# A change to a kernel

A Trainium2 kernel in raw Bass. Each change is traced through the code before it is run; then its result is given, and at the end why.

## The inputs

From the reference program:

~~~python
D_MODEL = 1024
BATCH = 1
SEQ = 512
DEPTH = 1
CHUNK = 64
N_META = 16
Q_BLOCK = 128
HEAD_DIM = 64
ROPE_DIM = HEAD_DIM // 4
ROPE_THETA = 500000.0
SB_HEADS = 8
DSA_HEADS = 8
KV_LATENT = 128
NOPE_DIM = HEAD_DIM - ROPE_DIM
IDX_HEADS = 8
IDX_DIM = 64
TOPK_MAX = 256
N_GROUPS = 4
EXP_PER_GROUP = 8
N_EXPERTS = N_GROUPS * EXP_PER_GROUP
TOP_E = 2
D_EXPERT = 512
EXPERT_BLOCK = 128
NORM_EPS = 1e-6
SB_W = SB_HEADS * HEAD_DIM
DSA_W = DSA_HEADS * HEAD_DIM
SPLITS = (SB_W, SB_W, SB_W, DSA_W, KV_LATENT, ROPE_DIM, IDX_HEADS * IDX_DIM, IDX_DIM, IDX_HEADS, D_MODEL, D_MODEL)
IN_WIDTH = 3 * SB_W + DSA_W + KV_LATENT + ROPE_DIM + IDX_HEADS * IDX_DIM + IDX_DIM + IDX_HEADS + 2 * D_MODEL
D_MIX = D_MODEL
CONV_CH = D_MIX // 2
CONV_GROUPS = 8
CONV_K = 3
N_HEADS = 8
N_KV_HEADS = 2
ATTN_WIDTH = N_HEADS * HEAD_DIM
KV_WIDTH = N_KV_HEADS * HEAD_DIM
IN_WIDTH_2 = 3 * CONV_CH + ATTN_WIDTH + 2 * KV_WIDTH
WINDOW = 128
BLOCK = 128
N_BUCKETS = 32
MAX_DISTANCE = 128
def setup_inputs(seed=0):
    out = dict(first_inputs(seed))
    for name, value in second_inputs(seed + 1).items():
        if name != "x":
            out[name + "_2"] = value
    return out
def setup_inputs(seed=0):
    import zlib
    import numpy as np
    out = dict(_drawn_inputs(seed))
    spreads = {}
    factors = {'b_group': 2.943,
     'b_router': 2.982,
     'q_norm_g_2': 4.786,
     'k_norm_g_2': 4.656,
     'sinks_2': 200.0}
    for name, (base, spread) in spreads.items():
        noise = np.random.default_rng([zlib.crc32(name.encode()), seed]).standard_normal(out[name].shape)
        drawn = base * np.exp(spread * noise) if base else spread * noise
        out[name] = jnp.asarray(drawn.astype(out[name].dtype))
    for name, factor in factors.items():
        out[name] = (out[name] * factor).astype(out[name].dtype)
    return out
~~~

## The kernel

This version passes the check below. Parts that the changes do not touch are left out, as marked.

~~~python
import numpy as np
import concourse.bass as bass
from concourse import mybir
from concourse.alu_op_type import AluOpType as ALU
from contextlib import ExitStack
from functools import partial
F32 = mybir.dt.float32
F32R = mybir.dt.float32r
U32 = mybir.dt.uint32
I32 = mybir.dt.int32
ACT = mybir.ActivationFunctionType
AX = mybir.AxisListType.X
T = 512
META = 16
TK = T + META
EPS = 1e-6
class Steps:
    def __init__(self, sem, by):
        self.sem, self.by, self.n, self.at, self.total = sem, by, 0, {}, None
# ... lines 20 to 28 left out
    def __getitem__(self, name):
        name = name if isinstance(name, tuple) else (name,)
        return self.sem, 1 if self.total is None else self.at[name]
    def now(self):
        return self.sem, self.n
    def end(self):
        return self.sem, 1 if self.total is None else self.total
    def restart(self):
        self.total, self.n = self.n, 0
class Counted:
    def then_inc(self, sem, value):
        return self
    def __call__(self, *args, **kw):
        return self
class Engine:
    def __init__(self, eng, counting):
        self.eng, self.counting, self.seen = eng, counting, {}
    def wait_ge(self, sem, value):
        if value > self.seen.get(id(sem), 0):
            self.seen[id(sem)] = value
            if not self.counting:
                self.eng.wait_ge(sem, value)
    def of(self, method):
        return Counted() if self.counting else method
# ... lines 53 to 63 left out
class Vector(Engine):
    def __init__(self, eng, counting):
# ... lines 66 to 71 left out
        self.match_replace = self.of(eng.match_replace)
        self.tensor_tensor_scan = self.of(eng.tensor_tensor_scan)
        self.tensor_tensor_reduce = self.of(eng.tensor_tensor_reduce)
        self.transpose = self.of(eng.transpose)
class Pool(Engine):
    def __init__(self, eng, counting):
# ... lines 78 to 84 stand in the diff
        super().__init__(eng, counting)
        self.dma_start = self.of(eng.dma_start)
ARENA = 53200
RING = 4096
O_TEMP = 16384
O_XT = 40960
O_CST = 45184
O_WORK = 47360
C_ID, C_ONE, C_NEG, C_TRI, C_UP, C_TRIM, C_SEL, C_M8, C_BLK, C_IOTA, C_SWAP = (
    0, 128, 256, 384, 512, 640, 768, 1008, 1016, 1144, 1272)
C_N = 1400
V_MIX, V_FFN, V_FIN, V_N1, V_N2, V_BADA, V_COND, V_CONV, V_CG, V_AG, V_QG, V_KG = (
    0, 8, 16, 24, 32, 40, 88, 96, 108, 112, 116, 117)
V_N = 118
# ... lines 99 to 101 left out
class Stage:
    def __init__(self, counter, name, engines):
        has = engines.split()
        self.pe = counter(name + "_pe") if "pe" in has else None
        self.ac = counter(name + "_act") if "ac" in has else None
        self.dv = counter(name + "_dve") if "dv" in has else None
        self.po = counter(name + "_pool") if "po" in has else None
    def all(self):
        return [x for x in (self.pe, self.ac, self.dv, self.po) if x is not None]
# ... lines 111 to 113 left out
def build(nc, A, ctx):
    with nc.sbuf_tensor("arena", [128, ARENA], F32) as AR:
        pass
    PS = ctx.enter_context(nc.psum_tensor("psum", [128, 8, 512], F32))
    counters = []
    def counter(name, by=1):
        counters.append(Steps(ctx.enter_context(nc.semaphore(name)), by))
        return counters[-1]
    def dma_counter(name):
        return counter("d_" + name, 16)
    names = {}
    def alias(off, words):
        if (off, words) not in names:
            with ExitStack() as before:
                if off:
                    before.enter_context(nc.sbuf_tensor(f"before_{off}_{words}", [128, off], F32))
                with nc.sbuf_tensor(f"rounded_{off}_{words}", [128, words], F32R) as r:
                    names[off, words] = r
        return names[off, words]
    def parts(tensor, a):
        return tensor[:, :].rearrange("p (s a b) -> p s a b", s=2, a=a)
    def at(off, n):
        return AR[:, off:off + n]
    def at3(off, a, b):
        return AR[:, off:off + a * b].rearrange("p (a b) -> p a b", a=a)
    def wait_all(eng, *stages):
        for stage in stages:
            for made in stage.all():
                eng.wait_ge(*made.end())
    XT = at3(O_XT, 8, TK)
    CST = at(O_CST, C_N)
    VEC = at(O_CST + C_N, V_N)
    SMALL = O_CST + C_N + V_N
    assert SMALL <= O_WORK
    IDENT = CST[:, C_ID:C_ID + 128]
    ONE = CST[:, C_ONE:C_ONE + 128]
# ... lines 150 to 154 left out
    MOD = at(SMALL, 48)
    SC8 = at(SMALL + 140, 8)
    assert SMALL + 148 <= O_WORK
    OW = O_WORK
# ... lines 159 to 162 left out
    KA = at3(o, 4, TK); o += 4 * TK
    QA = at3(o, 4, T); o += 4 * T
    VA = at3(o, 4, T); o += 4 * T
    QLAT = at3(o, 8, T); o_qlat = o; o += 8 * T
    QI = at3(o, 4, T); o_qi = o; o += 4 * T
    KI = at(o, TK); o += TK
# ... lines 169 to 173 left out
    WI = at3(o, 4, 8); o += 32
# ... lines 175 to 181 left out
    YA = at3(o, 4, T); o += 4 * T
    assert o <= O_XT, o
# ... lines 184 to 192 stand in the diff
    T2 = at(OW + 4 * TK, TK)
    QBN = at3(o_qlat, 4, T)
    ZERO = at(o_kmb + 3584, 512)
    assert o_kmb + 4096 <= O_XT
    CAP = 64
    NX = (1024 - 32) // CAP
    ROWS = 32 * CAP + NX * CAP
# ... lines 200 to 207 stand in the diff
        sp.dma_start(out=at(off, src.shape[1] if len(src.shape) == 2 else 4096), in_=src).then_inc(*ring[slot](*name))
    FULL, XONLY = halves(TK), [(0, T)]
    def inputs_sp(sp):
        sp.dma_start(out=MT, in_=A["metaT"]).then_inc(*d_gain())
        sp.dma_start(out=VEC, in_=A["vec"]).then_inc(*d_gain())
        xt = A["xT"].rearrange("(k p) t -> p k t", p=128)
        for i in range(4):
            sp.dma_start(out=XT[:, 2 * i:2 * i + 2, META:TK], in_=xt[:, 2 * i:2 * i + 2, :]).then_inc(*d_columns[i]("x", i))
        sp.dma_start(out=CST, in_=A["cst"]).then_inc(*d_in())
        for p in (0, 1):
            fetch(sp, p, p * RING, A["wp1"][p], "wp1", p)
        sp.dma_start(out=COS, in_=A["cos"]).then_inc(*d_tab())
        sp.dma_start(out=SIN, in_=A["sin"]).then_inc(*d_tab())
        sp.dma_start(out=WUK, in_=A["wukT"]).then_inc(*d_tab())
        sp.dma_start(out=WUV, in_=A["wuv"]).then_inc(*d_tab())
# ... lines 223 to 226 left out
        sp.dma_start(out=ybt[0:128 * n0, :].rearrange("(n p) c -> p n c", p=128),
                     in_=ZERO.unsqueeze(1).to_broadcast([128, n0, 512])).then_inc(*d_zero())
# ... lines 229 to 231 left out
        sp.dma_start(out=xb.rearrange("r (a c) -> (r a) c", a=2)[0:128 * nz, :].rearrange("(n p) c -> p n c", p=128),
                     in_=ZERO.unsqueeze(1).to_broadcast([128, nz, 512])).then_inc(*d_zero())
# ... lines 234 to 238 left out
    N1 = Stage(counter, "norm1", "pe ac dv po")
# ... lines 240 to 243 left out
    def norm1_pe(pe):
        pe.wait_ge(*d_in.end())
        for k in range(8):
            pe.wait_ge(*(N1.dv if k % 2 else N1.ac)["square", k])
            for i, (a, w) in enumerate(FULL):
                pe.matmul(PS[:, 5 + i, 0:w], ONE, SQ[:, k, a:a + w], k == 0, k == 7).then_inc(*N1.pe("sum", k, i))
    def norm1_ac(ac):
# ... lines 251 to 253 left out
        ac.activation(SC8, VEC[:, V_COND:V_COND + 8], ACT.Silu).then_inc(*N1.ac("cond"))
        ac.wait_ge(*N1.po["meta"])
        for k in (0, 2, 4, 6):
            ac.wait_ge(*d_columns[k // 2]["x", k // 2])
            ac.activation(SQ[:, k, :], XT[:, k, :], ACT.Square).then_inc(*N1.ac("square", k))
        for k in range(8):
            ac.activation(u_part(k, 0), XT[:, k, :], ACT.Copy, scale=gain(k)).then_inc(*N1.ac("upper", k))
        ac.wait_ge(*d_in.end())
    def norm1_dv(dv):
        gain = vec_gain(V_MIX)
        dv.wait_ge(*N1.po["meta"])
        for k in (1, 3, 5, 7):
            dv.wait_ge(*d_columns[k // 2]["x", k // 2])
            dv.tensor_tensor(SQ[:, k, :], XT[:, k, :], XT[:, k, :], ALU.mult).then_inc(*N1.dv("square", k))
        for k in range(8):
            dv.wait_ge(*N1.ac["upper", k])
# ... lines 270 to 272 left out
    def mean_dv(dv):
        dv.wait_ge(*N1.pe["sum", 7, 1])
        for i, (a, w) in enumerate(FULL):
            dv.tensor_scalar(RN[:, a:a + w], PS[:, 5 + i, 0:w], 1.0 / 1024, EPS, ALU.mult, ALU.add).then_inc(
                *(N1.dv("mean") if i else N1.dv()))
        dv.wait_ge(*N1.ac["root"])
        dv.reciprocal(RN, RN).then_inc(*N1.dv("scale"))
        dv.wait_ge(*N1.dv["scale"])
    def normed_dv(dv, k):
        dv.scalar_tensor_tensor(UT[:, k, :], XT[:, k, :], vec_gain(V_MIX)(k), RN, ALU.mult, ALU.mult).then_inc(*N1.dv("out", k))
# ... lines 283 to 305 stand in the diff
    RK = at(2 * RING + 3 * 2112 + T, TK)
    assert 2 * RING + 3 * 2112 + T + 2 * TK <= 4 * RING
    def ring2(p):
        return at3((p % 2) * RING, 8, 512)
    def proj_raw(j):
# ... lines 311 to 313 left out
        if j == 16:
            return at3(RING, 8, 136)[:, :, 0:128], ring[1]["wp1s"]
        return ring2(0)[:, :, 128 * (j - 17):128 * (j - 17) + 128], ring[0]["wp1", 5]
    def proj_sp(sp):
        def mod_pieces(a, b):
            for n in range(a, b):
# ... lines 320 to 350 stand in the diff
        for h in range(8):
            p0 = 64 * (h % 2) + 48
            sp.dma_start(out=QI[p0:p0 + 16, h // 2, :], in_=RI[16 * h:16 * h + 16, :]).then_inc(*d_rot())
        sp.dma_start(out=KI[48:64, :], in_=RK[0:16, :]).then_inc(*d_rot())
# ... lines 355 to 368 stand in the diff
            claim(*range(b, b + len(hs)))
            w = parts(WSP1[j % 3], 8)
            for i, (a, n) in enumerate(hs):
                for k in range(8):
                    pe.wait_ge(*N1.dv["lower", k])
# ... lines 374 to 377 left out
            ins.then_inc(*P.pe("chunk", j))
            if j in MOD_AT:
                mod_columns(MOD_AT[j])
        bank[5] = bank[6] = N1.dv["mean"]
# ... lines 382 to 387 left out
        pe.wait_ge(*ring[0]["wp1", 2])
        w = ring2(2)
        pe.wait_ge(*N1.dv["out", 7])
        for j in range(4):
            claim(VA_BANK[j])
            for k in range(8):
# ... lines 394 to 407 stand in the diff
            bank[QB_BANK[j]] = P.dv["qbn", j]
        def swapped(x, name, bs, m, hs, src):
            pe.wait_ge(*x)
            claim(*bs)
            for i, (a, n) in enumerate(hs):
                ins = pe.matmul(PS[0:m, bs[i], 0:n], SWAP[:, 48:64] if m == 16 else SWAP, src[:, a:a + n], True, True)
            ins.then_inc(*P.pe(name))
            for b in bs:
                bank[b] = P.dv[name[:2], "read"]
        project(12, 0, XONLY, META)
        bank[0] = P.dv["rb raw"]
        project(13, 4, FULL, 0)
        bank[4] = bank[5] = P.dv["kr raw"]
        swapped(P.dv["rb raw"], "rb swapped", [1], 128, XONLY, RB)
        project(14, 2, FULL, 0)
        bank[2] = bank[3] = P.dv["ckt"]
# ... lines 424 to 430 stand in the diff
            ins = pe.transpose(PS[:, 0, 128 * i:128 * i + 128], CKT[:, 128 * i:128 * i + 128], IDENT)
        ins.then_inc(*P.pe("ckv", 0))
        bank[0] = P.dv["ckv", 0]
        pe.transpose(PS[0:16, 1, 0:128], CKT[:, 512:528], IDENT).then_inc(*P.pe("ckv", 1))
        bank[1] = P.dv["ckv", 1]
        project(16, 6, XONLY, META)
        bank[6] = P.dv["ri raw"]
# ... lines 438 to 442 left out
        bank[2] = bank[3] = P.dv["rk", "read"]
        claim(0)
        w = at3(RING, 8, 136)
        for i in range(4):
            for k in range(8):
                ins = pe.matmul(PS[:, 0, 8 * i:8 * i + 8], UT[:, k, META + 128 * i:META + 128 * i + 128], w[:, k, 128:136],
# ... lines 449 to 455 stand in the diff
                scores_of(pe, 0)
            project(17 + j, 3 + j, XONLY, META)
            bank[3 + j] = P.dv["qi", j]
        claim(7)
        pe.wait_ge(*S.po["kmb"])
# ... lines 461 to 464 left out
        for x, h in enumerate(LATENT):
            p0 = 64 * (h % 2)
            claim(3 + x % 4)
            pe.matmul(PS[:, 3 + x % 4, :], WUK[p0:p0 + 48, h // 2, :], QBN[p0:p0 + 48, h // 2, :], True, True).then_inc(
# ... lines 469 to 473 left out
    def proj_ac(ac):
        made = [0]
        def ahead(j):
            while made[0] < min(j + 3, CHUNKS):
                i = made[0]
                made[0] += 1
                raw, there = proj_raw(i)
                ac.wait_ge(*there)
# ... lines 482 to 496 stand in the diff
            weights_ac(ac, 0, kt)
        ac.wait_ge(*S.pe["meta"])
        softplus(ac, PS[:, 7, :], EM, "meta soft")
        for x in (0, 2, 4, 6):
            h = LATENT[x]
            ac.wait_ge(*P.pe["qlat", h if h > 3 else 3])
# ... lines 503 to 509 stand in the diff
                i = made[0]
                made[0] += 1
                raw, there = proj_raw(i)
# ... lines 513 to 515 left out
                dv.tensor_tensor(v[:, 1], raw, v[:, 0].bitcast(F32), ALU.subtract).then_inc(*P.dv("split", i))
        def pair(x):
            return x.rearrange("p (a b) -> p a b", a=2)
        def rotate(name, a, b, m, n, base, out):
            nb = len(b.shape) - 1
            dv.wait_ge(*P.dv.now())
            dv.wait_ge(*P.pe[name + " swapped"])
            co, si, t1, t2, ou = (x[0:m, y:y + n] for x, y in ((COS, base), (SIN, base), (T1, 0), (T2, 0), (out, 0)))
            if nb == 2:
                co, si, t1, t2, ou = (pair(x) for x in (co, si, t1, t2, ou))
            dv.tensor_tensor(t1, a, co, ALU.mult).then_inc(*P.dv())
            dv.tensor_tensor(t2, b, si, ALU.mult).then_inc(*P.dv(name, "read"))
# ... lines 528 to 549 stand in the diff
            ahead(j)
            dv.wait_ge(*P.pe["chunk", j])
# ... lines 552 to 569 stand in the diff
        dv.tensor_tensor(VM.rearrange("p (h d) -> p h d", h=8), PS[:, 2, :].rearrange("p (h d) -> p h d", h=8),
                         CST[:, C_M8:C_M8 + 8].unsqueeze(2).to_broadcast([128, 8, 64]), ALU.mult).then_inc(*P.dv("vm"))
        for j in range(4):
# ... lines 573 to 584 stand in the diff
        rotate("rb", RB, PS[:, 1, :], 128, T, META, RB)
# ... lines 586 to 592 stand in the diff
        dv.tensor_tensor(pair(KI), PS[:, 4:6, 0:264], pair(RN), ALU.mult).then_inc(*P.dv("kin"))
        dv.wait_ge(*P.pe["ckv", 0])
        dv.tensor_copy(CKV[:, 0:4, :], PS[:, 0, :].rearrange("p (a b) -> p a b", a=4)).then_inc(*P.dv("ckv", 0))
# ... lines 596 to 614 stand in the diff
                    weights_dv(dv, 0, kt)
# ... lines 616 to 620 left out
        for x in (1, 3, 5, 7):
            h = LATENT[x]
            dv.wait_ge(*P.pe["qlat", h if h > 3 else 3])
# ... lines 624 to 629 stand in the diff
        for h in range(8):
# ... lines 631 to 640 stand in the diff
    OFF = [0, 512, 896, 1152]
    def by_tile(off):
        return [at(off + OFF[kt], NQ[kt]) for kt in range(4)]
    EX = [by_tile(OW + 2560 * i) for i in range(2)]
    PT = [by_tile(OW + 2560 * i + 1280) for i in range(2)]
    EM = EX[1][0]
# ... lines 647 to 661 left out
    def gate_upper(ac, i):
        if i > 2:
            ac.wait_ge(*D.pe["gate", i - 3])
        ac.wait_ge(*ring[(i // 4) % 2]["gates", i // 4])
        for half in range(2):
            ac.activation(GATE_HI[i % 3][half], gate_raw(i, half), ACT.Copy).then_inc(*D.ac("upper", i, half))
# ... lines 668 to 671 left out
                *D.po("lower", i, half))
# ... lines 673 to 691 stand in the diff
        wait_all(sp, P)
        wait_all(sp, S)
    def stick_pe(pe):
        bank = [None] * 8
        def claim(*bs):
            for b in bs:
                if bank[b] is not None:
                    pe.wait_ge(*bank[b])
        def scores(h):
# ... lines 701 to 707 stand in the diff
                scores(h + 1)
            halves_of = (PTH[i], PTL[i])
            for kt in (3, 2, 1, 0):
                pe.wait_ge(*S.dv["lower", h, kt])
                for x in range(2):
                    ins = pe.matmul(region(h, kt, 128 * kt), TRIR, halves_of[x][kt], False, kt == 3 and x == 1)
# ... lines 714 to 717 left out
                for x in AFTER[kt]:
                    bank[3 * i + x % 3 if x < 3 else 3 * i + 1] = S.ac["a", h, x]
            sel = SELR[:, 112 - 16 * h:240 - 16 * h]
# ... lines 721 to 723 left out
            ins.then_inc(*S.pe("sel", h))
# ... lines 725 to 742 stand in the diff
            pe.matmul(PS[:, j, :], VM2[:, 128 * j:128 * j + 128], PM, True, True).then_inc(*S.pe("meta y", j))
        wait_all(pe, S)
    def softplus(ac, z, e, *name):
        ac.activation(e, z, ACT.Abs).then_inc(*S.ac())
        ac.wait_ge(*S.ac.now())
        ac.activation(e, e, ACT.Exp, scale=-1.0).then_inc(*S.ac())
        ac.wait_ge(*S.ac.now())
        ac.activation(e, e, ACT.Ln, bias=1.0).then_inc(*S.ac(*name))
    def weights_ac(ac, h, kt):
# ... lines 752 to 757 left out
        if kt == 3:
            ac.wait_ge(*S.dv["keep", h, 1])
        softplus(ac, region(h, kt, 128 * kt), EX[h % 2][kt], "soft", h, kt)
    def stick_ac(ac):
        for h in range(8):
            for m, kt in enumerate((3, 2, 1, 0)):
# ... lines 764 to 766 left out
                for x in AFTER[kt]:
                    ac.activation(EX[h % 2][x], region(h, x, 128 * x), ACT.Exp).then_inc(*S.ac("a", h, x))
            if h < 7:
                weights_ac(ac, h + 1, 3)
            if h < 4:
                ac.activation(U_HI[h], UT[:, 2 * h:2 * h + 2, META:TK], ACT.Copy).then_inc(*S.ac("u", h))
        ac.wait_ge(*d_zero.end())
        gate_upper(ac, 0)
# ... lines 775 to 795 stand in the diff
            dv.wait_ge(*S.pe["sel", h - 2])
        dv.wait_ge(*S.ac["soft", h, kt])
# ... lines 798 to 804 stand in the diff
    def stick_dv(dv):
        for h in range(8):
            if h < 7:
                for kt in range(4):
# ... lines 809 to 818 stand in the diff
                dv.tensor_tensor(U_LO[y], UT[:, 2 * y:2 * y + 2, META:TK],
                                 U_HI[y].bitcast(F32), ALU.subtract).then_inc(*S.dv("u", y))
# ... lines 821 to 847 stand in the diff
    d_x2 = dma_counter("x_again")
# ... lines 849 to 866 left out
    def sparse_sp(sp):
# ... lines 868 to 873 left out
        sp.dma_start(out=XT[:, :, META:TK], in_=A["xT"].rearrange("(k p) t -> p k t", p=128)).then_inc(*d_x2())
        wait_all(sp, D)
    def sparse_pe(pe):
        bank = [None] * 8
        made = [0]
        def claim(*bs):
            for b in bs:
                if bank[b] is not None:
                    pe.wait_ge(*bank[b])
# ... lines 883 to 894 left out
        def index(n):
            nk, np_, w = keys_of(n)
            for h in range(8):
                j, p0, b = h // 2, 64 * (h % 2), 2 * (h % 2)
# ... lines 899 to 949 left out
        for h in range(8):
            j, p0 = h // 2, 64 * (h % 2)
            if h % 2 == 0:
                claim(j)
            pe.matmul(PS[p0:p0 + 64, j, :], WUV[:, h, :], OLAT[:, h, :], True, True).then_inc(*D.pe("y", h))
        wait_all(pe, D)
    def sparse_ac(ac):
        made = [0]
        def gate():
# ... lines 959 to 961 left out
            ac.activation(GAB[:, 2 * (GATES[i] % 8) + GATES[i] // 8, :], PS[:, 7, :], ACT.Copy).then_inc(*D.ac("gate", i))
# ... lines 963 to 978 left out
        before = None
        for n in range(4):
            nk, _, _ = keys_of(n)
# ... lines 982 to 984 left out
            for g in range(2):
# ... lines 986 to 990 left out
                for k in range(n + 2):
# ... lines 992 to 995 left out
                    ac.activation(PTR[0:m, k, :], PS[0:m, 4 + k % 2, :], ACT.Copy).then_inc(*D.ac("pt", n, g, k))
# ... lines 997 to 1006 left out
    def sparse_dv(dv):
        def view(n, x):
            nk, np_, _ = keys_of(n)
# ... lines 1010 to 1022 left out
        def best(n):
            nk, _, _ = keys_of(n)
# ... lines 1025 to 1040 left out
        for _ in best(0):
            pass
        before = None
# ... lines 1044 to 1075 left out
    def sparse_po(po):
        made = [1]
# ... lines 1078 to 1122 left out
        sp.dma_start(out=WGR[:, :, 0:36], in_=A["wgr"].rearrange("p (k e) -> p k e", k=8)).then_inc(*d_rt())
        sp.dma_start(out=BGR, in_=A["bgr"]).then_inc(*d_rt())
        sp.dma_start(out=SNK, in_=A["snk"]).then_inc(*d_rt())
        sp.dma_start(out=RB8[0:32, :], in_=A["relb"]).then_inc(*d_rt())
        sp.dma_start(out=HOT[0:32, :], in_=A["hot"]).then_inc(*d_rt())
        sp.dma_start(out=GFF, in_=A["gffn"]).then_inc(*d_rt())
# ... lines 1129 to 1177 left out
    def up_ac(ac):
        made = [0]
        def ahead(j):
            while made[0] < min(j + 4, 16):
                i = made[0]
                made[0] += 1
                raw, there, kk = up_raw(i)
# ... lines 1185 to 1210 left out
    def up_dv(dv):
        made = [0]
        def ahead(j):
            while made[0] < min(j + 4, 16):
                i = made[0]
                made[0] += 1
                raw, there, kk = up_raw(i)
# ... lines 1218 to 1318 left out
        sp.dma_start(out=at(off, 4096), in_=A[MATS[i % 3]][i // 3].rearrange(ROWS_IN[i % 3], p=128)).then_inc(
            *ring[s]("expert", i))
# ... lines 1321 to 1367 left out
    def route_ac(ac):
# ... lines 1369 to 1373 left out
        for n in range(4):
            b = (4, 0, 6, 4)[n]
            ac.wait_ge(*R.pe["token", n])
            ac.activation(UTOK[:, n, :].rearrange("p (a b) -> p a b", a=2), PS[:, b:b + 2, :], ACT.Copy,
                          scale=RN4[:, n:n + 1]).then_inc(*R.ac("token", n))
# ... lines 1379 to 1468 left out
        dv.tensor_copy(ROW.bitcast(U32), RF.rearrange("p i n -> p n i")).then_inc(*R.dv("row"))
# ... lines 1470 to 1517 left out
        for kt in range(4):
# ... lines 1519 to 1787 left out
        sp.dma_start(out=rs, in_=RSC).then_inc(*d_bias("rs"))
# ... lines 1789 to 1881 left out
    def final_dv(dv, ahead):
# ... lines 1883 to 1890 left out
        sums = PS[:, 0, 0:8].rearrange("p (n s) -> p s n", s=2)
# ... lines 1892 to 1930 left out
    def splits_ac(ac):
        made = [0]
        def ahead(j):
            while made[0] < min(j, 26):
                i = made[0]
                made[0] += 1
                raw, there = mix_raw(i)
# ... lines 1938 to 1942 left out
    def splits_dv(dv):
        made = [0]
        def ahead(j):
            while made[0] < min(j, 26):
                i = made[0]
                made[0] += 1
                raw, there = mix_raw(i)
# ... lines 1950 to 1959 left out
    def mix_pe(pe):
        final_pe(pe)
        before = [None] * 8
        def claim(b):
            if before[b] is not None:
                pe.wait_ge(*before[b])
# ... lines 1966 to 2016 left out
        def turned(n):
            kc0, _ = width(n)
# ... lines 2019 to 2029 left out
        def values(n):
            kc0, _ = width(n)
# ... lines 2032 to 2088 left out
        before[3] = F.dv["score", 3]
# ... lines 2090 to 2097 left out
        before[0], before[1], before[2], before[6] = F.dv["mean", 3], F.dv["normed", 3], F.dv["normed", 3], F.ac["y square", 3]
# ... lines 2099 to 2116 left out
    def mix_ac(ac):
# ... lines 2118 to 2133 left out
        def exponentials(n):
            kc0, _ = width(n)
# ... lines 2136 to 2141 left out
        def turned(n):
            kc0, _ = width(n)
# ... lines 2144 to 2211 left out
    def mix_dv(dv):
# ... lines 2213 to 2250 left out
        def turned(n):
            kc0, _ = width(n)
# ... lines 2253 to 2345 left out
    hs = nc.dram_tensor("hs", [128, 8, 512], F32, kind="Internal").ap()
    DT, SMALL_T = 320, 64
# ... lines 2348 to 2364 left out
    PX = at3(o, 8, 16); o += 128
    PI = [at3(o + 128 * i, 8, 16) for i in range(4)]; o += 512
    NA, NW = at(o, 512), at(o + 512, 512); o += 1024
    IAB = [at(o + 128 * i, 128) for i in range(2)]; o += 256
# ... lines 2369 to 2373 left out
    IDX = at(o, 128); o += 128
    IDXT = at(o, 128); o += 128
# ... lines 2376 to 2413 left out
        sp.dma_start(out=KEYS, in_=A["keysT"]).then_inc(*d_keys())
# ... lines 2415 to 2417 left out
        sp.dma_start(out=xs, in_=X).then_inc(*d_xs("xs"))
        sp.dma_start(out=hs, in_=H2).then_inc(*d_xs("hs"))
# ... lines 2420 to 2428 left out
        sp.dma_start(out=es[:, 0:6 * DT], in_=at(RING + 2048, 6 * DT)).then_inc(*d_es())
        sp.wait_ge(*Y.ac["out", 7])
        sp.dma_start(out=es[:, 6 * DT:8 * DT], in_=at(0, 2 * DT)).then_inc(*d_es())
# ... lines 2432 to 2508 left out
    def keys_dv(dv):
        def own():
            dv.wait_ge(*K.dv.now())
        def sums(h):
            va, vb = SV[:, :, 2 * h, :], SV[:, :, 2 * h + 1, :]
            own()
            dv.tensor_tensor(CU[:, :, 0:16], va[:, :, 0:1].to_broadcast([128, 4, 16]), vb, ALU.add).then_inc(*K.dv())
            for a0, a1, w, c in ((1, 4, 8, 16), (4, 8, 4, 40)):
                m = a1 - a0
                dv.tensor_tensor(CU[:, :, c:c + m * w].rearrange("p n (a b) -> p n a b", a=m),
                                 va[:, :, a0:a1].unsqueeze(3).to_broadcast([128, 4, m, w]),
                                 vb[:, :, 0:w].unsqueeze(2).to_broadcast([128, 4, m, w]), ALU.add).then_inc(*K.dv())
            dv.tensor_tensor(CU[:, :, 56:64], va[:, :, 8:16], vb[:, :, 0:1].to_broadcast([128, 4, 8]), ALU.add).then_inc(*K.dv())
            return [(CU[:, n, :], CV[:, n, :], TV[:, n, h, :], TI[:, n, h, :]) for n in range(4)]
# ... lines 2523 to 2586 left out
    early = [o]; o += 2 * DT
# ... lines 2588 to 2604 left out
    ROWS_OF = [at(x, 1024) for x in [o, o + 1024] + rows]
# ... lines 2606 to 2630 left out
    def gather_pe(pe):
        def turn(n):
# ... lines 2633 to 2635 left out
            for s in range(3 if n < 3 else 0):
                src = IAB[s] if s < 2 else PX.rearrange("p h k -> p (h k)")
# ... lines 2638 to 2643 left out
        for m in range(3):
            for x4 in range(QUADS_OF[m]):
# ... lines 2646 to 2655 left out
                n, step = chosen_in(q4)
                if step == TURN:
                    turn(n)
    def gather_ac(ac):
# ... lines 2660 to 2677 left out
        for m in range(3):
            for x4 in range(QUADS_OF[m]):
# ... lines 2680 to 2692 left out
                n, step = chosen_in(q4)
# ... lines 2694 to 2700 left out
    def gather_dv(dv):
# ... lines 2702 to 2799 left out
        for _ in choice(0):
# ... lines 2801 to 2803 left out
        for m in range(3):
            for x4 in range(QUADS_OF[m]):
# ... lines 2806 to 2808 left out
                n, step = chosen_in(q4)
# ... lines 2810 to 2819 left out
    def gather_po(po):
# ... lines 2821 to 2835 left out
        for m in range(3):
            for x4 in range(QUADS_OF[m]):
# ... lines 2838 to 2840 left out
                n, step = chosen_in(q4)
# ... lines 2842 to 2852 left out
    FEW, REST, ROUNDS = SMALL_T, 128, 32
# ... lines 2854 to 2862 left out
    ROWS_IN_TURN = []
# ... lines 2864 to 2879 left out
        sp.dma_start(out=at(RAW[c % 3], 2048), in_=A["uT" if kind == "u" else "v"][4 * g + a // 2]).then_inc(*ring[c % 3]("raw", c))
    def g_piece(sp, p):
        sp.dma_start(out=at(GSL[p % 2], 4 * DT), in_=gd[:, p].rearrange("p t r -> p (t r)")).then_inc(*ring[3 + p % 2]("g", p))
    def g_slice(g, a):
        return at(GSL[a // 4], 4 * DT).rearrange("p (t r) -> p t r", r=4)[:, :, a % 4]
    def dense_sp(sp):
# ... lines 2886 to 2896 left out
        sp.dma_start(out=H2R, in_=hs[:, :, 0:DT]).then_inc(*d_hl("h"))
# ... lines 2898 to 2914 left out
        sp.dma_start(out=at(FB, 8 * DT), in_=es).then_inc(*d_first())
# ... lines 2916 to 2921 left out
        sp.dma_start(out=H2S, in_=hs[:, :, DT:512]).then_inc(*d_hrest("rest"))
        sp.dma_start(out=X, in_=xs).then_inc(*d_xl("x"))
        def piece(c):
# ... lines 2925 to 2950 left out
    def dense_po(po):
# ... lines 2952 to 2956 left out
        for i, (kind, k, c) in enumerate(ROWS_IN_TURN):
            if i < len(ROWS_OF) and QUARTER_OF[i]:
                po.wait_ge(*d_gd[0][QUARTER_OF[i]]["g", 2])
            if i >= len(ROWS_OF):
                was, before, _ = ROWS_IN_TURN[i - len(ROWS_OF)]
                po.wait_ge(*(E.pe["round", before] if was == "round" else E.dv[was, before]))
            if kind == "dot":
                src, column = A["u_rows"], IDX[:, k:k + 1]
            elif kind == "few dot":
                src, column = A["u_rows"], IDX2[:, k:k + 1]
            elif kind == "sum":
                src, column = A["v_rows"], IDX2[:, k:k + 1]
            else:
                src, column = A["v_rows"], IDXT[:, 32 * c + k:32 * c + k + 1]
# ... lines 2971 to 3108 left out
    def dense_dv(dv):
# ... lines 3110 to 3133 left out
        for j, (kind, g, a) in enumerate(UNITS):
# ... lines 3135 to 3156 left out
            for k in DOTS.get(j, []):
                row, there = rows_of("dot", k, 0)
# ... lines 3159 to 3161 left out
            for k in FEW_DOTS.get(j, []):
                row, there = rows_of("few dot", k, 0)
# ... lines 3164 to 3166 left out
            for k in SUMS.get(j, []):
                row, there = rows_of("sum", k, 0)
# ... lines 3169 to 3234 left out
def layout(i):
# ... lines 3236 to 3244 left out
    QA, KA, VA, QB, CK, KRP, QI, KI, WI, GA, GB = 0, 512, 1024, 1536, 2048, 2176, 2192, 2704, 2768, 2776, 3800
# ... lines 3246 to 3294 left out
    o["wada"] = tiles(a["w_ada_2"][0], 512)
# ... lines 3296 to 3327 left out
~~~

## The check

Each version is built for the chip and then run in the instruction-level simulator with its race detector on. The run must end, and the outputs must be finite and agree with the reference within bounds. A version can fail by a data race, a semaphore race, a deadlock, NaN or inf, wrong values, a read of memory that it has not written, or a refusal by the build. The simulator fills memory that was never written with NaN and refuses most reads of bytes that still belong to an earlier tile.

## Change 1, to the kernel above

~~~diff
--- before.py
+++ after.py
@@ -78,7 +78,6 @@
         super().__init__(eng, counting)
         self.memset, self.tensor_copy = self.of(eng.memset), self.of(eng.tensor_copy)
         self.tensor_scalar, self.tensor_tensor = self.of(eng.tensor_scalar), self.of(eng.tensor_tensor)
-        self.affine_select = self.of(eng.affine_select)
         self.dma_start, self.indirect_dma_start = self.of(eng.dma_start), self.of(eng.indirect_dma_start)
 class Sync(Engine):
     def __init__(self, eng, counting):
@@ -184,9 +183,9 @@
     SQ = at3(O_TEMP + 8 * TK, 8, TK)
     RN = at(2 * RING + 3 * 2112 + T + TK, TK)
     MT = at3(OW + 3 * TK, 8, META)
-    EARLY = 10
-    MOD_SUM = [at(o_qi + 512 * i, 512) for i in range(2)]
-    MOD_ROW = [at(x, 512) for x in (o_qi + 1024, o_qi + 1536, OW, OW + 5 * TK)]
+    SUM_PLACES, ROW_PLACES = 3, 5
+    MOD_SUM = [at(o_qi + 512 * i, 512) for i in range(SUM_PLACES)]
+    MOD_ROW = [at(x, 512) for x in (o_qi + 1536, OW, OW + 5 * TK, 2 * RING + 3 * 2112, 2 * RING + 3 * 2112 + T)]
     COS = at(OW + TK, TK)
     SIN = at(OW + 2 * TK, TK)
     T1 = at(OW + 3 * TK, TK)
@@ -200,8 +199,8 @@
     xb = nc.dram_tensor("xb", [ROWS, 1024], F32, kind="Internal").ap()
     yb = nc.dram_tensor("yb", [ROWS, 1024], F32, kind="Internal").ap()
     d_in, d_tab, d_zero, d_rot, d_gain = (dma_counter(x) for x in ("in", "tables", "zero", "rotated", "gains"))
-    d_mod_sum = [dma_counter(f"mod_sum{i}") for i in range(2)]
-    d_mod_row = [dma_counter(f"mod_row{i}") for i in range(4)]
+    d_mod_sum = [dma_counter(f"mod_sum{i}") for i in range(SUM_PLACES)]
+    d_mod_row = [dma_counter(f"mod_row{i}") for i in range(ROW_PLACES)]
     d_columns = [dma_counter(f"columns{i}") for i in range(4)]
     ring = [dma_counter(f"ring{i}") for i in range(9)]
     def fetch(sp, slot, off, src, *name):
@@ -283,23 +282,24 @@
     def root_ac(ac):
         ac.wait_ge(*N1.dv["mean"])
         ac.activation(RN, RN, ACT.Sqrt).then_inc(*N1.ac("root"))
-    TRIR, NEGR, SELR = (alias(O_WORK - x, w)[:, :] for x, w in ((496, 128), (368, 128), (240, 240)))
-    assert SMALL + 148 <= O_WORK - 496
+    TRIR, NEGR, SELR, HUGE = (alias(O_WORK - x, w)[:, :] for x, w in ((496, 128), (368, 128), (240, 240), (O_WORK - 2 * RING - 7936, 128)))
+    assert SMALL + 148 <= O_WORK - 496 and 3 * 2112 + T + 2 * TK <= 7936
     def norm1_po(po):
         po.wait_ge(*d_gain.end())
         po.tensor_copy(XT[:, :, 0:META], MT).then_inc(*N1.po("meta"))
         po.wait_ge(*d_in.end())
         po.tensor_copy(TRIR, TRI).then_inc(*N1.po())
         po.tensor_copy(NEGR, NEG).then_inc(*N1.po())
+        po.tensor_scalar(HUGE, IDENT, 2.0 ** 100, None, ALU.mult).then_inc(*N1.po())
         po.tensor_copy(SELR, CST[:, C_SEL:C_SEL + 240]).then_inc(*N1.po("constants"))
-    P = Stage(counter, "proj", "pe ac dv")
+    P = Stage(counter, "proj", "pe ac dv po")
     WSP1 = [alias(o_qlat + 4 * T, 2048), alias(o_kmb, 2048), alias(OW + 6 * TK, 2048)]
     SWAP = CST[:, C_SWAP:C_SWAP + 128]
     CHUNKS = 21
     LATENT = (4, 5, 6, 7, 0, 1, 2, 3)
     KA_BANK, QA_BANK, VA_BANK, QB_BANK = (0, 2, 4, 0), (6, 2, 3, 4), (5, 0, 1, 6), (3, 4, 5, 1)
-    MOD_AT = {5: 0, 7: 1, 8: 6, 10: 7, 12: 8, 15: 9}
-    MOD_STEPS = {1: 2, 2: 2, 3: 2, 4: 4, 5: 4, 6: 4, 7: 4, 8: 4, 9: 4, 10: 4, 11: 4, 12: 4, 13: 4}
+    MOD_AT = {2: 0, 4: 1, 6: 2, 7: 3, 8: 6, 10: 7, 12: 8, 13: 9, 15: 10, 16: 11}
+    MOD_STEPS = [5] * 16 + [0] * 5
     UR = at3(OW + 3 * TK, 8, 128)
     VM = at(OW + 6 * TK + 2048, T)
     RI = at(2 * RING + 3 * 2112, T)
@@ -320,31 +320,30 @@
                 c, k = n // 8, n % 8
                 src = A["wada"][c][:, 512 * k:512 * k + 512]
                 if k == 0:
-                    if c > 1:
-                        sp.wait_ge(*P.pe["mod", c - 2])
-                    sp.dma_start(out=MOD_SUM[c % 2], in_=src).then_inc(*d_mod_sum[c % 2]("piece", c))
+                    if c >= SUM_PLACES:
+                        sp.wait_ge(*P.pe["mod", c - SUM_PLACES])
+                    sp.dma_start(out=MOD_SUM[c % SUM_PLACES], in_=src).then_inc(*d_mod_sum[c % SUM_PLACES]("piece", c))
                 else:
                     x = 7 * c + k - 1
-                    if x > 3:
-                        sp.wait_ge(*P.dv["mod", (x - 4) // 7, (x - 4) % 7 + 1])
-                    sp.dma_start(out=MOD_ROW[x % 4], in_=src).then_inc(*d_mod_row[x % 4]("piece", x))
-        mod_pieces(0, 5)
+                    if x >= ROW_PLACES:
+                        sp.wait_ge(*P.po["mod", (x - ROW_PLACES) // 7, (x - ROW_PLACES) % 7 + 1])
+                    sp.dma_start(out=MOD_ROW[x % ROW_PLACES], in_=src).then_inc(*d_mod_row[x % ROW_PLACES]("piece", x))
+        mod_pieces(0, 8)
         sp.wait_ge(*P.dv["split", 3])
         fetch(sp, 0, 0, A["wp1"][2], "wp1", 2)
-        mod_pieces(5, 13)
+        mod_pieces(8, 28)
         sp.wait_ge(*P.dv["split", 7])
         fetch(sp, 1, RING, A["wp1"][3], "wp1", 3)
-        mod_pieces(13, 58)
+        mod_pieces(28, 58)
         sp.wait_ge(*P.pe["vm"])
         fetch(sp, 0, 0, A["wp1"][4], "wp1", 4)
-        mod_pieces(58, 62)
+        mod_pieces(58, 70)
         sp.wait_ge(*P.dv["split", 11])
         fetch(sp, 1, RING, A["wp1s"], "wp1s")
-        mod_pieces(62, 8 * EARLY)
+        mod_pieces(70, 90)
         sp.wait_ge(*P.dv["split", 15])
         fetch(sp, 0, 0, A["wp1"][5], "wp1", 5)
-        sp.wait_ge(*P.pe["chunk", 20])
-        fetch(sp, 2, 2 * RING, A["wada"][10], "wada", 10)
+        mod_pieces(90, 96)
         sp.wait_ge(*P.dv["kin"])
         sp.wait_ge(*P.dv["rk"])
         sp.wait_ge(*P.dv["qi", 3])
@@ -355,14 +354,15 @@
         sp.dma_start(out=KI[112:128, :], in_=RK[0:16, :]).then_inc(*d_rot())
     def proj_pe(pe):
         bank = [None] * 8
+        pe.wait_ge(*N1.po["constants"])
         def claim(*bs):
             for b in bs:
                 if bank[b] is not None:
                     pe.wait_ge(*bank[b])
         def mod_columns(c):
-            pe.wait_ge(*P.dv["mod", c, 7])
+            pe.wait_ge(*P.po["mod", c, 7])
             for k in range(4):
-                ins = pe.matmul(PS[:, 7, 4 * c + k:4 * c + k + 1], MOD_SUM[c % 2][:, 128 * k:128 * k + 128], ONE[:, 0:1], True, True)
+                ins = pe.matmul(PS[:, 7, 4 * c + k:4 * c + k + 1], MOD_SUM[c % SUM_PLACES][:, 128 * k:128 * k + 128], ONE[:, 0:1], True, True)
             ins.then_inc(*P.pe("mod", c))
         def project(j, b, hs, base):
             pe.wait_ge(*P.dv["split", j])
@@ -394,14 +394,13 @@
                 ins = pe.matmul(PS[:, VA_BANK[j], :], UT[:, k, META + 128 * j:META + 128 * j + 128], w[:, k, :], k == 0, k == 7)
             ins.then_inc(*P.pe("va", j))
             bank[VA_BANK[j]] = (P.dv if j % 2 else P.ac)["va", j]
-            if j:
-                mod_columns(1 + j)
+            if j in (1, 3):
+                mod_columns(4 + j // 2)
         pe.wait_ge(*P.dv["ur"])
         claim(2)
         for k in range(8):
             ins = pe.matmul(PS[:, 2, :], UR[:, k, :], w[:, k, :], k == 0, k == 7)
         ins.then_inc(*P.pe("vm"))
-        mod_columns(5)
         bank[2] = P.dv["vm"]
         for j in range(4):
             project(8 + j, QB_BANK[j], XONLY, META)
@@ -424,7 +423,7 @@
         swapped(P.dv["kr raw"], "kr swapped", [0, 1], 128, FULL, KR)
         project(15, 4, FULL, 0)
         bank[4] = bank[5] = P.dv["kin"]
-        bank[7] = P.dv["mod early"]
+        bank[7] = P.dv["mod"]
         pe.wait_ge(*P.dv["ckt"])
         claim(0, 1)
         for i in range(4):
@@ -449,7 +448,7 @@
                                 k == 0, k == 7)
         ins.then_inc(*P.pe("wi"))
         bank[0] = P.dv["wi"]
-        swapped(P.dv["ri raw"], "ri swapped", [7], 128, XONLY, RI)
+        swapped(P.dv["ri raw"], "ri swapped", [1], 128, XONLY, RI)
         for j in range(4):
             if j == 3:
                 claim(0, 1, 2)
@@ -482,15 +481,32 @@
                 if i >= 3:
                     ac.wait_ge(*P.pe["chunk", i - 3])
                 ac.activation(parts(WSP1[i % 3], 8)[:, 0], raw, ACT.Copy).then_inc(*P.ac("split", i))
+        done = [0]
+        def mod_steps(count):
+            for n in range(done[0], done[0] + count):
+                c, k = n // 8, n % 8
+                x = 7 * c + k - 1
+                if k == 0:
+                    row, piece = MOD_SUM[c % SUM_PLACES], d_mod_sum[c % SUM_PLACES]["piece", c]
+                else:
+                    row, piece = MOD_ROW[x % ROW_PLACES], d_mod_row[x % ROW_PLACES]["piece", x]
+                ac.wait_ge(*piece)
+                ac.activation(row, row, ACT.Copy, scale=SC8[:, k:k + 1]).then_inc(*P.ac("scaled", c, k))
+            done[0] += count
         ahead(0)
         root_ac(ac)
+        ac.wait_ge(*N1.ac["cond"])
         for j in range(8):
             ahead(j)
+            mod_steps(MOD_STEPS[j])
         for j in (0, 2):
             ac.wait_ge(*P.pe["va", j])
             ac.activation(VA[:, j, :], PS[:, VA_BANK[j], :], ACT.Copy).then_inc(*P.ac("va", j))
+            mod_steps(8)
         for j in range(8, CHUNKS):
             ahead(j)
+            mod_steps(MOD_STEPS[j])
+        assert done[0] == 96
         ac.preload_act_table_set("natural_log_exp_and_others")
         ac.wait_ge(*P.dv["ri"])
         for kt in range(4):
@@ -503,7 +519,6 @@
             ac.activation(QLAT[:, h, :], PS[:, 3 + x % 4, :], ACT.Copy).then_inc(*P.ac("qlat", h))
         wait_all(ac, P)
     def proj_dv(dv):
-        step[0] = 0
         made = [0]
         def ahead(j):
             while made[0] < min(j + 3, CHUNKS):
@@ -528,22 +543,6 @@
             dv.wait_ge(*P.dv[name, "read"])
             dv.tensor_tensor(ou, t1, t2, ALU.add).then_inc(*P.dv(name))
         RX = RN[:, META:TK]
-        done = [0]
-        def mod_steps(count):
-            for _ in range(min(count, 8 * EARLY - done[0])):
-                c, k = done[0] // 8, done[0] % 8
-                done[0] += 1
-                total = MOD_SUM[c % 2]
-                if k == 0:
-                    dv.wait_ge(*d_mod_sum[c % 2]["piece", c])
-                    dv.tensor_scalar(total, total, SC8[:, 0:1], None, ALU.mult).then_inc(*P.dv("mod", c, 0))
-                else:
-                    x = 7 * c + k - 1
-                    dv.wait_ge(*d_mod_row[x % 4]["piece", x])
-                    dv.wait_ge(*P.dv["mod", c, k - 1])
-                    dv.scalar_tensor_tensor(total, MOD_ROW[x % 4], SC8[:, k:k + 1], total, ALU.mult, ALU.add).then_inc(
-                        *P.dv("mod", c, k))
-        dv.wait_ge(*N1.ac["cond"])
         ahead(0)
         mean_dv(dv)
         for j in range(4):
@@ -552,18 +551,14 @@
             dv.tensor_tensor(pair(KA[:, j, :]), PS[:, KA_BANK[j]:KA_BANK[j] + 2, 0:264], pair(RN), ALU.mult).then_inc(*P.dv("ka", j))
             normed_dv(dv, 2 * j)
             normed_dv(dv, 2 * j + 1)
-            mod_steps(MOD_STEPS.get(j, 0))
         for j in range(4):
             ahead(4 + j)
             dv.wait_ge(*P.pe["chunk", 4 + j])
             dv.scalar_tensor_tensor(QA[:, j, :], PS[:, QA_BANK[j], :], 0.125, RX, ALU.mult, ALU.mult).then_inc(*P.dv("qa", j))
-            mod_steps(MOD_STEPS[4 + j])
         dv.wait_ge(*N1.dv["out", 7])
-        mod_steps(8)
         for j in (1, 3):
             dv.wait_ge(*P.pe["va", j])
             dv.tensor_copy(VA[:, j, :], PS[:, VA_BANK[j], :]).then_inc(*P.dv("va", j))
-            mod_steps(16 if j == 1 else 6)
         dv.tensor_copy(UR.rearrange("p k (r m) -> p k r m", r=8),
                        UT[:, :, 0:META].unsqueeze(2).to_broadcast([128, 8, 8, META])).then_inc(*P.dv("ur"))
         dv.wait_ge(*P.pe["vm"])
@@ -573,12 +568,10 @@
             ahead(8 + j)
             dv.wait_ge(*P.pe["chunk", 8 + j])
             dv.scalar_tensor_tensor(QBN[:, j, :], PS[:, QB_BANK[j], :], 0.125, RX, ALU.mult, ALU.mult).then_inc(*P.dv("qbn", j))
-            mod_steps(MOD_STEPS[8 + j])
         dv.wait_ge(*d_tab.end())
         ahead(12)
         dv.wait_ge(*P.pe["chunk", 12])
         dv.scalar_tensor_tensor(RB, PS[:, 0, :], 0.125, RX, ALU.mult, ALU.mult).then_inc(*P.dv("rb raw"))
-        mod_steps(MOD_STEPS[12])
         ahead(13)
         dv.wait_ge(*P.pe["chunk", 13])
         dv.tensor_tensor(pair(KR), PS[:, 4:6, 0:264], pair(RN), ALU.mult).then_inc(*P.dv("kr raw"))
@@ -586,7 +579,6 @@
         ahead(14)
         dv.wait_ge(*P.pe["chunk", 14])
         dv.tensor_tensor(pair(CKT), PS[:, 2:4, 0:264], pair(RN), ALU.mult).then_inc(*P.dv("ckt"))
-        mod_steps(80)
         rotate("kr", pair(KR), PS[:, 0:2, 0:264], 128, TK, 0, KR)
         ahead(15)
         dv.wait_ge(*P.pe["chunk", 15])
@@ -596,19 +588,22 @@
         dv.wait_ge(*P.pe["ckv", 1])
         dv.tensor_copy(CKV[0:16, 4, :], PS[0:16, 1, 0:128]).then_inc(*P.dv("ckv", 1))
         ahead(16)
-        dv.wait_ge(*P.pe["mod", 9])
-        dv.tensor_tensor(MOD[:, 0:40], PS[:, 7, 0:40], VEC[:, V_BADA:V_BADA + 40], ALU.add).then_inc(*P.dv("mod early"))
         dv.wait_ge(*P.pe["chunk", 16])
+        dv.wait_ge(*P.po["mod", 11, 7])
         dv.tensor_tensor(RI, PS[:, 6, :], RX, ALU.mult).then_inc(*P.dv("ri raw"))
         rotate("rk", PS[0:16, 2:4, 0:264], PS[0:16, 4:6, 0:264], 16, TK, 0, RK)
         dv.wait_ge(*P.pe["wi"])
         dv.tensor_copy(WI, PS[:, 0, 0:32].rearrange("p (a b) -> p a b", a=4)).then_inc(*P.dv("wi"))
         ahead(17)
-        rotate("ri", RI, PS[:, 7, :], 128, T, META, RI)
+        rotate("ri", RI, PS[:, 1, :], 128, T, META, RI)
         for j in range(4):
             ahead(17 + j)
             dv.wait_ge(*P.pe["chunk", 17 + j])
+            if j < SUM_PLACES:
+                dv.wait_ge(*P.pe["mod", 9 + j])
             dv.tensor_tensor(QI[:, j, :], PS[:, 3 + j, :], RX, ALU.mult).then_inc(*P.dv("qi", j))
+            if j == 2:
+                dv.tensor_tensor(MOD, PS[:, 7, 0:48], VEC[:, V_BADA:V_BADA + 48], ALU.add).then_inc(*P.dv("mod"))
             if j == 2:
                 dv.tensor_copy(VM2, VM).then_inc(*P.dv("vm2"))
                 for kt in range(4):
@@ -624,6 +619,13 @@
             dv.tensor_copy(QLAT[:, h, :], PS[:, 3 + x % 4, :]).then_inc(*P.dv("qlat", h))
         wait_all(dv, P)
     def proj_po(po):
+        for c in range(12):
+            total = MOD_SUM[c % SUM_PLACES]
+            for k in range(1, 8):
+                po.wait_ge(*P.ac["scaled", c, k])
+                if k > 1:
+                    po.wait_ge(*P.po["mod", c, k - 1])
+                po.tensor_tensor(total, total, MOD_ROW[(7 * c + k - 1) % ROW_PLACES], ALU.add).then_inc(*P.po("mod", c, k))
         po.wait_ge(*P.pe["chunk", 19])
         po.memset(KMB, 0.0).then_inc(*S.po("zero"))
         po.wait_ge(*S.po["zero"])
@@ -631,10 +633,6 @@
             p0 = 64 * (h % 2)
             ins = po.tensor_copy(KMB[p0:p0 + 64, h // 2, 16 * h:16 * h + 16], KA[p0:p0 + 64, h // 2, 0:META])
         ins.then_inc(*S.po("kmb"))
-        po.wait_ge(*S.po["kmb"])
-        for kt in range(4):
-            po.wait_ge(*S.dv["keep", 0, kt])
-            strict(po, PT[0][kt][:, 0:128], "keep", 0, kt)
         wait_all(po, P)
     S = Stage(counter, "stick", "pe ac dv po")
     NQ = [T - 128 * kt for kt in range(4)]
@@ -673,19 +671,17 @@
     def region(h, kt, a):
         i = h % 2
         return PS[:, 3 * i + 1, 0:128] if kt == 3 else PS[:, 3 * i + kt, a:T]
-    def late_sum(c):
-        return at3(c % 4 * RING, 8, 512)
     def scores_of(pe, h):
         j, p0 = h // 2, 64 * (h % 2)
         for kt in range(4):
             c = META + 128 * kt
-            pe.matmul(region(h, kt, 128 * kt), KA[p0:p0 + 64, j, c:c + 128], QA[p0:p0 + 64, j, 128 * kt:T],
-                      kt < 3, False).then_inc(*S.pe("z", h, kt))
+            z = region(h, kt, 128 * kt)
+            pe.matmul(z, KA[p0:p0 + 64, j, c:c + 128], QA[p0:p0 + 64, j, 128 * kt:T], kt < 3, False)
+            pe.matmul(z[:, 0:128], HUGE, TRIR, False, False).then_inc(*S.pe("z", h, kt))
     def stick_sp(sp):
         sp.wait_ge(*P.dv["split", 20])
         fetch(sp, 0, 0, A["wp1"][6], "gates", 0)
         sp.wait_ge(*d_rot.end())
-        fetch(sp, 3, 3 * RING, A["wada"][11], "wada", 11)
         zeros_sp(sp)
         sp.wait_ge(*S.pe["sel", 7])
         fetch(sp, 1, RING, A["wp1"][7], "gates", 1)
@@ -701,7 +697,6 @@
             i = h % 2
             claim(3 * i, 3 * i + 1, 3 * i + 2)
             scores_of(pe, h)
-        pe.wait_ge(*N1.po["constants"])
         for h in range(8):
             i, j, p0 = h % 2, h // 2, 64 * (h % 2)
             if h < 7:
@@ -725,18 +720,11 @@
             if h % 2 == 0:
                 claim(6)
             for kt in range(4):
-                pe.wait_ge(*S.po["a", h, kt])
+                pe.wait_ge(*S.ac["a", h, kt])
                 ins = pe.matmul(PS[p0:p0 + 64, 6, 128 * kt:T], VA[:, kt, 64 * h:64 * h + 64], EX[i][kt], kt == 0, kt == 3)
             ins.then_inc(*S.pe("y", h))
             if h % 2 == 1:
                 bank[6] = S.dv["ya", j]
-        claim(5)
-        for c in (10, 11):
-            pe.wait_ge(*S.dv["ada", c, 7])
-            for k in range(4):
-                ins = pe.matmul(PS[:, 5, 4 * (c - 10) + k:4 * (c - 10) + k + 1], late_sum(c)[:, 0, 128 * k:128 * k + 128],
-                                ONE[:, 0:1], True, True)
-        ins.then_inc(*S.pe("ada"))
         pe.wait_ge(*S.ac["meta a"])
         for j in range(4):
             claim(j)
@@ -775,21 +763,6 @@
         ac.wait_ge(*S.pe["sel", 7])
         ac.activation(PM, PS[:, 7, :], ACT.Exp).then_inc(*S.ac("meta a"))
         wait_all(ac, S)
-    step = [0]
-    def sums(dv, count):
-        for _ in range(count):
-            c, k = 10 + step[0] // 8, step[0] % 8
-            if c == 12:
-                return
-            step[0] += 1
-            w = late_sum(c)
-            if k == 0:
-                dv.wait_ge(*ring[c % 4]["wada", c])
-                dv.tensor_scalar(w[:, 0, :], w[:, 0, :], SC8[:, 0:1], None, ALU.mult).then_inc(*S.dv("ada", c, 0))
-            else:
-                dv.wait_ge(*S.dv["ada", c, k - 1])
-                dv.scalar_tensor_tensor(w[:, 0, :], w[:, k, :], SC8[:, k:k + 1], w[:, 0, :], ALU.mult, ALU.add).then_inc(
-                    *S.dv("ada", c, k))
     def weights_dv(dv, h, kt):
         if h > 1 and kt == 0:
             dv.wait_ge(*S.pe["y", h - 2])
@@ -798,7 +771,7 @@
         dv.scalar_tensor_tensor(PT[h % 2][kt], region(h, kt, 128 * kt), 0.0, EX[h % 2][kt], ALU.max, ALU.add).then_inc(
             *S.dv("keep", h, kt))
     def parts_dv(dv, h, kt):
-        dv.wait_ge(*S.po["keep", h, kt])
+        dv.wait_ge(*S.dv["keep", h, kt])
         dv.tensor_copy(PTH[h % 2][kt], PT[h % 2][kt]).then_inc(*S.dv("upper", h, kt))
         dv.wait_ge(*S.dv["upper", h, kt])
         dv.tensor_tensor(PTL[h % 2][kt], PT[h % 2][kt], PTH[h % 2][kt].bitcast(F32), ALU.subtract).then_inc(*S.dv("lower", h, kt))
@@ -809,10 +782,7 @@
                     weights_dv(dv, h + 1, kt)
                     if kt:
                         parts_dv(dv, h + 1, kt - 1)
-                    if h > 1 and kt < 3:
-                        sums(dv, 1)
                 parts_dv(dv, h + 1, 3)
-                sums(dv, 1)
             if h in (1, 2, 3, 4):
                 y = h - 1
                 dv.wait_ge(*S.ac["u", y])
@@ -821,27 +791,14 @@
             if h % 2 == 1:
                 dv.wait_ge(*S.pe["y", h])
                 dv.tensor_copy(YA[:, h // 2, :], PS[:, 6, :]).then_inc(*S.dv("ya", h // 2))
-        dv.wait_ge(*S.pe["ada"])
-        dv.tensor_tensor(MOD[:, 40:48], PS[:, 5, 0:8], VEC[:, V_BADA + 40:V_BADA + 48], ALU.add).then_inc(*S.dv("mod"))
         for j in range(4):
             dv.wait_ge(*S.pe["meta y", j])
             dv.wait_ge(*S.dv["ya", j])
             dv.tensor_tensor(YA[:, j, :], YA[:, j, :], PS[:, j, :], ALU.add).then_inc(*S.dv("y", j))
         wait_all(dv, S)
-    def strict(po, x, *name):
-        po.affine_select(out=x, in_=x, pattern=[[1, 128]], compare_op=ALU.is_gt, fill=0.0,
-                         base=0, channel_multiplier=-1).then_inc(*S.po(*name))
     def stick_po(po):
         po.wait_ge(*P.pe["chunk", 20])
         po.memset(ZERO, 0.0).then_inc(*S.po("zeros"))
-        for h in range(8):
-            for made, x in (("keep", 0), ("keep", 1), ("a", 2), ("keep", 2), ("a", 3), ("a", 1), ("a", 0), ("keep", 3)):
-                if made == "a":
-                    po.wait_ge(*S.ac["a", h, x])
-                    strict(po, EX[h % 2][x][:, 0:128], "a", h, x)
-                elif h < 7:
-                    po.wait_ge(*S.dv["keep", h + 1, x])
-                    strict(po, PT[(h + 1) % 2][x][:, 0:128], "keep", h + 1, x)
         gate_lower(po, 0)
         wait_all(po, S)
     D = Stage(counter, "sparse", "pe ac dv po")
~~~

### Trace

1. The hunks in order.
 - Pool loses `affine_select`.
 - `MOD_SUM` goes from 2 to 3 places and `MOD_ROW` from 4 to 5, with matching DMA semaphores.
 - A new rounded constant `HUGE` appears. Norm1 Pool writes 2^100 times identity into it.
 - Stage `P` gains a Pool counter, and `MOD_AT` and `MOD_STEPS` are rescheduled for all 12 columns.
 - `proj_sp` streams 96 pieces; the `wada` ring fetches go.
 - ACT scales the pieces, Pool adds them, and PE's `mod_columns` waits for Pool.
 - "ri swapped" moves from bank 7 to bank 1. `MOD` is formed once, in `proj_dv`.
 - `scores_of` adds a mask matmul, and every `strict` call with its waits goes.
 - `sums`, `late_sum` and the PE "ada" block go.

2. Does `HUGE` overlap anything live? Its offset is 2*4096 + 7936 = 16128, ending at 16256, below `O_TEMP` = 16384. `RI` is 14528..15040, `RK` 15040..15568, `RN` 15568..16096. The old slot 3 load covered 12288..16384 during stick while `U_HI`, `PTH` and `PTL` were in use, so those cannot lie there. The new diff removes that load. `GATE_HI` is unseen, but `gate_upper` follows ACT's wait on `S.pe["sel", 7]`, after the last score matmul. Nothing printed overwrites it.

3. Is `HUGE` written before it is read? Pool writes it after `d_in.end()` and before the `"constants"` increment. `proj_pe` now begins with `pe.wait_ge(*N1.po["constants"])`, ahead of `scores_of(pe, 0)`. The wait removed from `stick_pe` is therefore covered on the same queue.

4. Is the mask the right triangle and sign? `strict` kept column q minus partition k > 0. The mask adds `HUGE.T @ TRIR` = 2^100 * TRI[k, q]. `TRIR` as stationary operand turns positive `keep` values into the exponent's subtracted suffix sum. So TRI[m, k] must be -1 for m >= k, the own softplus included. Read as [k, q], that is -1 for k >= q, exactly the entries `strict` zeroed. The definition line of the table is left out; this follows from its use.

5. Do masked values stay finite? For z near -1.27e30, `Abs` gives 1.27e30, `Exp` with scale -1 gives 0, and `Ln` with bias 1 gives 0. `max(z, 0) + 0` gives keep 0. Later sums leave z hugely negative, so the final `Exp` is 0. That reproduces both fills without NaN or inf.

6. Do the accumulate flags work in the shared bank? kt=1 and kt=3 both live in bank 3i+1, at columns 128..512 and 0..128. kt=1 starts with the flag set and clears the bank's bits; its mask adds at 128..256. kt=3 without the flag finds clear bits and overwrites, and its mask then adds. The Trainium skill's PSUM page states exactly this idiom for disjoint columns. The `z` increment moved to the mask matmul, so readers of z wait for it too.

7. Can SP, ACT, Pool and PE block each other? ACT steps are 5 each for j=0..7 (40), two lots of 8 (56), then 5 each for j=8..15 (96).
 - First trips: j=0 takes pieces 0..4, free at once. j=1 makes split 3 from chunk 0, then takes 5..9. SP holds piece 8 for DVE split 3, which needs ACT split 3, already issued. Piece 5 (x=5) needs Pool (0,1), scaled in j=0.
 - PE after chunk 2 waits Pool (0,7), scaled in j=1, which needs only chunk 0. Piece 24 needs `mod` 0 and is taken at j=4, after chunk 3's wait.
 - Middle: PE waits on column 3 after chunk 7 (piece 31, j=6), and on column 4 after va 1 (piece 39, j=7). Column 5 after va 3 needs piece 47, scaled in the 8 steps after va 0. Piece 58 waits for `vm`, taken at j=8, and `vm` needs only steps up to 47.
 - Late: column 6 after chunk 8 needs piece 55, done before j=8. Piece 72 needs `mod` 6 and piece 80 needs `mod` 7, both given before ACT reaches them. Piece 88 (j=14) needs `mod` 8 after chunk 12.
 - Last: piece 90 needs DVE split 15, made after chunk 12. Piece 95 (x=83) needs x=78, which is (11,2), piece 90. Column 11 after chunk 16 needs piece 95, scaled at j=15, which waits for chunk 14 only. No cycle.

8. Are the row and sum buffers ordered? A row is loaded by DMA, scaled in place by ACT after its piece semaphore, read by Pool after `scaled`, and reloaded after `P.po["mod", ...]` of x-5. Pool's first add also reads the scaled sum; ACT scaled (c,0) before (c,1) on a strict FIFO queue. Each later add waits on the previous one. The sum is reloaded only after `P.pe["mod", c - SUM_PLACES]`.

9. Do later owners wait? `RI` and `RK` coincide with row places 3 and 4. "ri raw" follows `dv.wait_ge(*P.po["mod", 11, 7])`, and `RK` comes later on DVE. `QI` 0..2 are the sum places, guarded by `P.pe["mod", 9 + j]`: columns 9, 10, 11 use places 0, 1, 2. `QI` 3 is row place 0, already drained. `EX` at `OW` is written after ACT's wait on `P.dv["ri"]`. Other owners of `OW` and `OW + 5 * TK` are left out; both were row places before.

10. Bank 7: columns 0..47 each use the start flag, which clears bits but not data. DVE reads all 48 after `P.pe["mod", 11]`, at j=2. The later `claim(7)` waits for `P.dv["mod"]`. Bank 1: "ri swapped" claims `P.dv["ckv", 1]`, then sets the bank to `P.dv["ri", "read"]`, which `claim(0, 1, 2)` takes before the scores.

11. Are the new operands legal? ACT Copy with a [128,1] scale already appears in norm1, and `SC8` is covered by the wait on `N1.ac["cond"]`. Pool's adds touch only SBUF, on matching partitions, with waits between. The mask matmul's operands are both rounded tensors.

12. Do removed waits leave a reader loose? `parts_dv` now waits on `S.dv["keep", ...]`, and the `y` matmuls on `S.ac["a", ...]`, the last writers. `S.dv["mod"]` is gone; no printed line still names it, while unseen ones cannot be checked.

13. No fault was found. The riskiest new access is the DMA of rows into 14528..15552, shared with `RI` and `RK`; the wait on `P.po["mod", 11, 7]` closes it. The forecast is a pass, with left-out buffer owners as the remaining risk.

Verdict before the run: it passes the check (chance of passing: 83 in 100).

### Result

The version passed the check. It also gave the right result on a Trainium2 chip.

## Why change 1 passed

A near version failed with a data race:

~~~text
RaceCondition: Single-core race (core 0)
READ(arena) without proper synchronization with prior op WRITE(arena) which is DVE instruction #71, but this READ is only synchronized with DVE instructions through #56.
Prior Instruction I-18308 : DVE TensorTensor wait:S[proj_pe]>=37 out=[dt.float32@arena_set+14528:[[53200, 128], [1, 512]]] in=[dt.float32@psum_set+3072:[[4096, 128], [1, 512]], dt.float32@arena_set+15584:[[53200, 128], [1, 512]]] op=AluOpType.mult  update:S[proj_dve]++1
[cut]
~~~

From that version to this one:

~~~diff
--- before.py
+++ after.py
@@ -590,4 +590,5 @@
         ahead(16)
         dv.wait_ge(*P.pe["chunk", 16])
+        dv.wait_ge(*P.po["mod", 11, 7])
         dv.tensor_tensor(RI, PS[:, 6, :], RX, ALU.mult).then_inc(*P.dv("ri raw"))
         rotate("rk", PS[0:16, 2:4, 0:264], PS[0:16, 4:6, 0:264], 16, TK, 0, RK)
~~~

The easiest place to break was the new home of the streamed rows. `MOD_ROW` gained places at `2 * RING + 3 * 2112` = 14528 and 15040, the words of `RI` and, less its tail, `RK`. The last row, x = 83 for (11, 7), goes to place 83 % 5 = 3, which is `RI`.

DVE's "ri raw" waits for `P.pe["chunk", 16]`, which is not enough. `MOD_AT` has `16: 11`, so PE posts chunk 16 first and only then waits for `P.po["mod", 11, 7]`. Chunk 16 therefore proves Pool finished column 10, not 11. The message agrees: the writer waits for `S[proj_pe]>=37`. Counting 16 earlier chunks, 11 columns, 4 va, vm, two swaps and two ckv gives 36, so 37 is chunk 16.

Without the extra line, the DVE write at 14528 is unordered with a later read. The cut message does not name the reader; likely it is Pool's add of row 83. DVE's `ahead(16)` makes split 18 from ACT's upper half, which ACT writes after scaling row 83, so ACT's scaling should already be ordered (that wait is in left-out lines). The added `dv.wait_ge(*P.po["mod", 11, 7])` puts ACT's scaling and Pool's last add before "ri raw", and before `RK`, later on DVE. The deciding rule, a read needing synchronization with the prior write of the same bytes, comes from the message; the missing order comes from the code. The kernel before the change kept its `MOD_ROW` places out of these words; its ring load of column 11 covered them only after `d_rot.end()`.

The trace in hindsight. Step 9 decided it, and step 13 named the line the near version lacks. It called the DMA the risky access; the message shows a read.

Step 7 has two slips. "Piece 5 (x=5) needs Pool (0,1)": piece 5 has x = 4 and needs no wait; x = 5 is piece 6. "waits for chunk 14 only": `ahead(15)` also waits on `there` for split 17, which is `ring[0]["wp1", 5]`, and each piece waits on its DMA. Neither makes a cycle.

Step 2 has a slip too: `gate_upper(ac, 0)` stands before ACT's wait on `S.pe["sel", 7]`, not after it. It does stand after ACT's exponentials of head 7 in the same queue, whose waits are left out.

Step 4 inferred the triangle's sign from its use, and steps 2, 9 and 12 touch left-out lines. The pass settles these doubts for the simulator; the reported correct chip result supports them there.

To carry over. When streamed buffers are moved onto words that a later result will own, check that the owner's first write waits for the last consumer of the last streamed piece; a matrix-engine count posted just before that consumer is awaited does not prove it.
